# A four-layer encoder step with three attention kinds and gated outputs

A Trainium2 kernel in Tile, and a series of changes to it. Each change is traced through the code, then its result is given.

The kernel runs four layers, of kinds a, b, c and a, over 576 tokens held transposed in SBUF as `xT`, with the operands of the projections split into a high and a low float32r part so that three matmuls form one product. An opening loop loads x and the first weights, `feed` writes the gain-scaled parts and sums squares into `acc`, and `stats` turns that sum into the per-token factor `rr`, which `spread` broadcasts over partitions into `rb`. Each layer projects into PSUM, normalises, transposes through the PE, runs its attention units interleaved with filler units by `mix`, multiplies by a gate from `gates`, and projects back in `out_proj`. TensorE does matmuls and transposes, ScalarE the activations and high parts, VectorE and GpSimd the low parts and elementwise work, and the sync queue the DMAs. Tiles rotate through tagged slots of the pools, and the tile framework derives all waits from the recorded reads and writes.

## The inputs

The reference program's inputs, by name, type and shape:

~~~text
x_prompt: float32 [1, 512, 1024]
x_sample: float32 [1, 64, 1024]
cache_a_k: float32 [2, 1, 256, 8, 128]
cache_a_v: float32 [2, 1, 256, 8, 128]
cache_b_k: float32 [1, 1, 128, 4, 64]
cache_b_v: float32 [1, 1, 128, 4, 64]
cache_c_kv: float32 [1, 1, 256, 256]
cache_c_kr: float32 [1, 1, 256, 32]
a_norm: float32 [2, 1024]
a_w_in: float32 [2, 1024, 4096]
a_q_norm: float32 [2, 128]
a_k_norm: float32 [2, 128]
a_rel_bias: float32 [2, 8, 257]
a_w_out: float32 [2, 1024, 1024]
b_norm: float32 [1, 1024]
b_w_in: float32 [1, 1024, 2560]
b_q_norm: float32 [1, 64]
b_k_norm: float32 [1, 64]
b_sinks: float32 [1, 16]
b_w_out: float32 [1, 1024, 1024]
c_norm: float32 [1, 1024]
c_w_in: float32 [1, 1024, 1824]
c_q_a_norm: float32 [1, 512]
c_w_qb: float32 [1, 512, 1536]
c_kv_a_norm: float32 [1, 256]
c_w_kvb: float32 [1, 256, 2048]
c_q_norm: float32 [1, 96]
c_k_norm: float32 [1, 96]
c_w_out: float32 [1, 1024, 1024]
~~~

## The kernel

This version passes the check below. Parts that the changes do not touch are left out, as marked.

~~~python
from contextlib import ExitStack
import numpy as np
import concourse.bass as bass
import concourse.tile as tile
from concourse import mybir
from concourse._compat import with_exitstack
F32 = mybir.dt.float32
F32R = mybir.dt.float32r
BF16 = mybir.dt.bfloat16
I32 = mybir.dt.int32
AF = mybir.ActivationFunctionType
ALU = mybir.AluOpType
AX = mybir.AxisListType.X
PSUM = bass.MemoryType.PSUM
D = 1024
KD = 8
SEQ = 512
DEC = 64
TOK = SEQ + DEC
PAST = 256
EPS = 1e-6
NEG = -1e30
WS = 4
QB = 4
QSB = 3
GP = {0: [2], 1: [3], 2: [4], 4: [5], 7: [6]}
POST = (6, 7)
CT = (7,)
WB = 8
BQ = 2
TT = [(0, 128), (128, 128), (256, 128), (384, 128), (512, 64)]
HALF = TOK // 2
WT = 2 * TOK + DEC
@with_exitstack
def encoder_step(ctx: ExitStack, tc: tile.TileContext, I, O):
    nc = tc.nc
    V, S, G, PE = nc.vector, nc.scalar, nc.gpsimd, nc.tensor
    ld = nc.sync.dma_start
    const = ctx.enter_context(tc.tile_pool(name="const", bufs=1))
    big = ctx.enter_context(tc.tile_pool(name="big", bufs=1))
    ogp = ctx.enter_context(tc.tile_pool(name="ogp", bufs=1))
    wp = ctx.enter_context(tc.tile_pool(name="wp", bufs=WB))
    work = ctx.enter_context(tc.tile_pool(name="work", bufs=2))
    tiny = ctx.enter_context(tc.tile_pool(name="tiny", bufs=6))
    ps = ctx.enter_context(tc.tile_pool(name="ps", bufs=2, space=PSUM))
    def sb(n, tag, bufs=None, dt=F32, pool=work):
        return pool.tile([128, n], dt, tag=tag, name=tag, bufs=bufs)
    def ps_mm():
        return ps.tile([128, 512], F32, tag="mm", name="mm", bufs=3)
    def ps_any(i):
        return ps_mm() if i % 5 < 3 else ps_s()
    def ps_s():
        return ps.tile([128, 512], F32, tag="s", name="s", bufs=2)
    def ps_t():
        return ps.tile([128, 512], F32, tag="t", name="t", bufs=2)
    def ps_o():
        return ps.tile([128, 512], F32, tag="o", name="o", bufs=1)
    def v3(ap, n):
        return ap.rearrange("p (a b) -> p a b", b=n)
    def v4(ap, m, n):
        return ap.rearrange("p (a b c) -> p a b c", b=m, c=n)
    def bc(ap, *shape):
        return ap.to_broadcast(list(shape))
    ident = sb(128, "ident", pool=const)
# ... lines 65 to 67 left out
    der = sb(32, "der", pool=const)
    mhalf = sb(1, "mhalf", pool=const)
    V.memset(mhalf, -0.5)
    half = [sb(512, f"half{i}", pool=const) for i in range(2)]
    exz = sb(512, "exz", pool=const)
    for z in half:
        G.memset(z[DEC:], 0.0)
    G.memset(exz, 0.0)
    turn = [0]
    def rows_of(tn):
        if tn == 128:
            return sb(512, "qs", QSB)
        turn[0] ^= 1
        return half[turn[0]]
    ones = sb(128, "ones", pool=const)
    V.memset(ones, 1.0)
    rb = sb(TOK, "rb", pool=const)
    rr = sb(5, "rr", pool=const)
    ep = sb(5, "ep", pool=const)
    late = [None]
    weng = [V]
    def load_x(pool, src):
        xs = []
        for k in range(KD):
            xk = sb(TOK, f"x{k}", pool=pool)
            late[0] = ld(xk, src[128 * k : 128 * k + 128, :]).ins
            xs.append(xk)
        return xs
    def rstd(ss, tn, n, inv, t=None):
        r = sb(n, "nv", pool=tiny)[:tn]
        e = EPS if t is None else ep[:tn, t : t + 1]
        for lo, hi, f in inv if isinstance(inv, list) else [(0, n, inv)]:
            V.tensor_scalar(out=r[:, lo:hi], in0=ss[:, lo:hi], scalar1=f, scalar2=e, op0=ALU.mult, op1=ALU.add)
        G.tensor_tensor(out=r, in0=r, in1=bc(mhalf[:tn], tn, n), op=ALU.pow)
        return r
    def split(h, l, src, eng=None):
        S.activation(h, src, AF.Copy)
        (eng or G).tensor_tensor(out=l, in0=src, in1=h.bitcast(F32), op=ALU.subtract)
    def load_w(srcs, n, inner=None):
        w = sb(512, "ws", WS, pool=wp)
        c = 0
        for s in srcs:
            if inner:
                ld(v3(w[:, :n], inner), s)
            else:
                m = s.shape[-1]
                ld(w[:, c : c + m], s)
                c += m
        h = sb(512, "wh", dt=F32R, pool=wp)
        l = sb(512, "wl", dt=F32R, pool=wp)
        split(h[:, :n], l[:, :n], w[:, :n], weng[0])
        return h, l
    def load_chunk(w, cols, kn=KD):
        n = sum(c[1] for c in cols)
        return [load_w([w[128 * k : 128 * k + 128, c0 : c0 + cn] for c0, cn in cols], n) for k in range(kn)]
    def load_packed(w, c0, n):
        step = 512 // n
        pieces = []
        for k in range(0, KD, step):
            src = w[128 * k : 128 * (k + step), c0 : c0 + n].rearrange("(a p) c -> p a c", p=128)
            h, l = load_w([src], 512, n)
            pieces += [(h[:, n * i : n * i + n], l[:, n * i : n * i + n]) for i in range(step)]
        return pieces
    def lo_at(t0, nh):
        return nh if t0 == nh - DEC else nh + DEC + t0
    def mm_tok(xT, nh, t0, tn, pieces, n, p=None, c0=0, w0=0):
# ... lines 134 to 153 left out
        return lo
    def tr(out, in_, perm=None):
        PE.transpose(out, in_, perm or ident)
    def pairs_of(tn, n, w, op):
        qs = rows_of(tn) if tn == 128 else sb(512, "qs", QSB)
        pt = v3(ps_t()[:, : n * tn], tn)
        if tn == 128:
            op(v3(qs[:, : n * w], w), slice(0, n))
        else:
            for e in range(2):
                op(v3(qs[64 * e : 64 * e + 64, : n * w // 2], w), slice(e, n, 2))
        return qs, pt, 128 // tn
    def hl_evac(dst_h, dst_l, src):
        S.activation(dst_h, src, AF.Copy)
        V.tensor_tensor(out=dst_l, in0=src, in1=dst_h.bitcast(F32), op=ALU.subtract)
    def new_acc(pool):
        acc = sb(5 * 128, "acc", pool=pool)
        V.memset(acc[:, TOK:], 1.0)
        return acc
    def feed(k, xk, g, xT, pool, eng, acc):
        S.activation(xT[:, k, :TOK], xk, AF.Copy, scale=g[:, k : k + 1])
        V.scalar_tensor_tensor(out=xT[:, k, TOK + DEC :], in0=xk, scalar=g[:, k : k + 1], in1=xT[:, k, :TOK].bitcast(F32),
                               op0=ALU.mult, op1=ALU.subtract)
        S.activation(xT[:, k, TOK : TOK + DEC], xT[:, k, 2 * TOK :].bitcast(F32), AF.Copy)
        if k == 0:
            S.activation(acc[:, :TOK], xk, AF.Square, scale=1.0 / 32)
        else:
            sq = sb(TOK, "xsq", 2, pool=pool)
            S.activation(sq, xk, AF.Square, scale=1.0 / 32)
            eng.tensor_tensor(out=acc[:, :TOK], in0=acc[:, :TOK], in1=sq, op=ALU.add)
    def stats(pool, acc):
        pt = ps_t()
        for t in range(5):
            PE.matmul(pt[:, 2 * t : 2 * t + 2], acc[:, 128 * t : 128 * t + 128], ones[:, 0:2], start=True, stop=True)
        ve = sb(5, "ve", pool=tiny)
        V.tensor_scalar(out=ve, in0=v3(pt[:, :10], 2)[:, :, 0], scalar1=EPS, scalar2=None, op0=ALU.add)
        end = V.tensor_scalar(out=ep, in0=ve, scalar1=EPS, scalar2=None, op0=ALU.mult)
        G.tensor_tensor(out=rr, in0=ve, in1=bc(mhalf, 128, 5), op=ALU.pow)
        return end.ins
    def spread():
        for (a, b, ts) in ((0, SEQ, range(4)), (SEQ, TOK, (4,))):
            dg = sb(512, "ex", 4)
            for i, t in enumerate(ts):
                V.tensor_scalar(out=dg[:, 128 * i : 128 * i + 128], in0=ident, scalar1=rr[:, t : t + 1], scalar2=None, op0=ALU.mult)
            pb = ps_t()[:, : b - a]
            PE.matmul(pb, ones, dg[:, : b - a], start=True, stop=True)
            S.activation(rb[:, a:b], pb, AF.Copy)
    def og_tiles():
        pairs = [v3(sb(2 * TOK, f"o{b}", pool=ogp), TOK) for b in range(KD // 2)]
        return [p[:, m] for p in pairs for m in range(2)], pairs
    def big_xT():
        return v3(big.tile([128, KD * WT], F32R, tag="T", name="T"), WT)
    def gates(xT, w, c0, ogs, done=None):
        st = []
        def half(m, og, hf):
            if not st:
                st.append(load_packed(w, c0, 128 * len(ogs)))
            pieces = st[0]
            cs = slice(hf * HALF, hf * HALF + HALF)
            ls = slice(TOK + DEC + cs.start, TOK + DEC + cs.stop)
            p = ps_mm()[:, :HALF]
            for k, (h, l) in enumerate(pieces):
                wh = h[:, m * 128 : m * 128 + 128]
                wl = l[:, m * 128 : m * 128 + 128]
                PE.matmul(p, wh, xT[:, k, cs], start=(k == 0), stop=False)
                PE.matmul(p, wh, xT[:, k, ls], start=False, stop=False)
                PE.matmul(p, wl, xT[:, k, cs], start=False, stop=(k == KD - 1))
            zt = v3(sb(TOK, "sq", 2), HALF)
            z, th = zt[:, 0, :], zt[:, 1, :]
            V.tensor_tensor(out=z, in0=p, in1=rb[:, cs], op=ALU.mult)
            S.activation(th, z, AF.Tanh, scale=0.5)
            g = th if done else og[:, cs]
            V.scalar_tensor_tensor(out=g, in0=th, scalar=1.0, in1=z, op0=ALU.add, op1=ALU.mult)
            if done:
                G.tensor_tensor(out=og[:, cs], in0=og[:, cs], in1=g, op=ALU.mult)
            if done and hf == 1:
                done(m)
        return [lambda m=m, og=og, hf=hf: half(m, og, hf) for m, og in enumerate(ogs) for hf in range(2)]
    def run(units):
        for u in units:
            u()
    def mix(main, fill):
        n, f = len(main), 0
        for i, u in enumerate(main):
            u()
            while f < len(fill) * (i + 1) // n:
                fill[f]()
                f += 1
    def split_o(oT, b, src):
        S.activation(oT[:, b, :TOK], src, AF.Copy)
        (V if b % 2 == 0 else G).tensor_tensor(out=oT[:, b, TOK:], in0=src, in1=oT[:, b, :TOK].bitcast(F32), op=ALU.subtract)
# ... lines 245 to 261 left out
    def o_evac(dst, o_ps, has_gate=False):
        if has_gate:
            V.scalar_tensor_tensor(out=dst, in0=o_ps, scalar=0.5, in1=dst, op0=ALU.mult, op1=ALU.mult)
        else:
            S.activation(dst, o_ps, AF.Copy, scale=0.5)
    def layer_a(li, xT, first=None):
        w = I["a_w_in"][li]
        with tc.tile_pool(name=f"la{li}", bufs=1, reuse_waits="tile") as lp:
# ... lines 270 to 274 left out
                def unit(t, t0, tn):
                    if not st:
                        st.append(load_chunk(w, [(2048 + 512 * pp, 512)]))
                    if pp not in vs:
                        vs[pp] = v3(sb(5 * 512, "v", 2, pool=lp), 512)
                        G.memset(vs[pp][DEC:, 4, :], 0.0)
                    vt = vs[pp]
                    p = mm_tok(xT, TOK, t0, tn, st[0], 512, ps_any(t) if pieces else None)
                    S.activation(vt[:tn, t, :], p, AF.Copy, scale=rr[:tn, t : t + 1])
                    ld(O["av"][li, t0 : t0 + tn, 512 * pp : 512 * pp + 512], vt[:tn, t, :])
                return [lambda t=t, t0=t0, tn=tn: unit(t, t0, tn) for t, (t0, tn) in enumerate(TT)]
            def qk_units(pr):
                st = []
                def unit(t, t0, tn):
# ... lines 289 to 298 left out
                    r = rstd(ss, tn, 4, 1.0 / 128, t)
                    def put(out, js):
                        V.tensor_tensor(out=out, in0=v3(p, 128)[:, js], in1=bc(r[:, js].unsqueeze(2), tn, out.shape[1], 128), op=ALU.mult)
                    qs, pt, n = pairs_of(tn, 4, 128, put)
# ... lines 303 to 319 left out
            def softmax_tail(e, tot, rows):
                ri = sb(1, "ri", pool=tiny)[:rows]
                V.reciprocal(ri, tot)
                V.tensor_scalar(out=e, in0=e, scalar1=ri, scalar2=None, op0=ALU.mult)
            R = I["a_rel"]
            def attn_units(pr):
                h0 = 2 * pr
                v0 = 256 * (pr % 2)
                st = {}
                def soft(s, bias, n, ex=None):
                    nm = sb(1, "nm", pool=tiny)
                    tot = sb(1, "tot", pool=tiny)
                    if ex is None:
                        ex = sb(512, "ex", 4)[:, :n]
                    V.tensor_tensor_reduce(out=ex, in0=s, in1=bias, scale=-1.0, scalar=1e38,
                                           op0=ALU.add, op1=ALU.min, accum_out=nm)
                    S.activation(ex, ex, AF.Exp, bias=nm, scale=-1.0, accum_out=tot)
                    softmax_tail(ex, tot, 128)
                    return ex
# ... lines 339 to 366 left out
                def sample():
# ... lines 368 to 373 left out
                    for e in range(2):
                        src = R[li, h0 + e]
                        ld(bs[64 * e : 64 * e + 64], bass.AP(tensor=src.tensor, offset=src.offset + 192, ap=[[1, 64], [1, 320]]))
                    s = ps_s()[:, :320]
                    for e in range(2):
# ... lines 379 to 381 left out
                    soft(s, bs, 320, exz[:, :320])
                    pt = v3(ps_t(), 128)
                    for c in range(3):
                        tr(pt[:, c, :], exz[:, 128 * c : 128 * c + 128], flip2)
                    pts = v3(sb(512, "pts", 2), 128)
                    S.activation(pts[:, 0:3, :], pt[:, 0:3, :], AF.Copy)
# ... lines 388 to 397 left out
            def gate(pr, done=lambda m: None):
                return gates(xT, w, 3072 + 256 * pr, ogs[2 * pr : 2 * pr + 2], done)
            run(v_units(0, first))
            u = qk_units(0)
            u[0]()
            weng[0] = V
            run(u[1:])
            spread()
            for p in range(4):
                fill = []
# ... lines 408 to 415 left out
    def copy_caches(anchor):
        with tc.issue_after(anchor.ins):
            for la in range(2):
                ld(O["ak_c"][la], I["cache_a_k"][la, 0].rearrange("t h d -> t (h d)"))
                ld(O["av_c"][la], I["cache_a_v"][la, 0].rearrange("t h d -> t (h d)"))
            for nm in ("k", "v"):
                ld(O[f"b{nm}_c"], I[f"cache_b_{nm}"][0, 0, 64:].rearrange("t h d -> t (h d)"))
    def layer_b(xT):
        w = I["b_w_in"][0]
        with tc.tile_pool(name="lb", bufs=1, reuse_waits="tile") as lp:
            qg, kg = der[:, 2:3], par[:, 6:7]
            sk, sks, nsk, nsks = par[:, 8:24], par[:, 24:32], der[:, 8:24], der[:, 24:32]
            ogs, pairs = og_tiles()
            def rsb(n, tag, bufs=1):
                return sb(n, tag, bufs, dt=F32R, pool=lp)
            kh, kl = [v3(rsb(4 * SEQ, f"k{i}"), SEQ) for i in range(2)]
            kch, kcl = [v3(rsb(4 * 192, f"kc{i}"), 192) for i in range(2)]
            vt = v3(sb(5 * 256, "v", pool=lp), 256)
            G.memset(vt[DEC:, 4, :], 0.0)
            vc = sb(256, "vc", pool=lp)
            ld(vc, I["cache_b_v"][0, 0].rearrange("t h d -> t (h d)"))
            kst = v3(sb(512, "ex", 4), 128)
            with tc.issue_after(late[0]):
                for e in range(2):
                    ld(kst[64 * e : 64 * e + 64], I["cache_bkT"].rearrange("h p t -> p h t"))
            split(kch[:, :, :128], kcl[:, :, :128], kst)
            def hl(h, l, src, g):
                S.activation(h, src, AF.Copy, scale=g)
                V.scalar_tensor_tensor(out=l, in0=src, scalar=g, in1=h.bitcast(F32), op0=ALU.mult, op1=ALU.subtract)
            pieces = load_chunk(w, [(1024, 512)])
            for t, (t0, tn) in enumerate(TT):
                p = mm_tok(xT, TOK, t0, tn, pieces, 512)
                sq = sb(512, "sq", 2)[:tn, :256]
                S.activation(sq, p[:, :256], AF.Square)
                S.activation(vt[:tn, t, :], p[:, 256:], AF.Copy, scale=rr[:tn, t : t + 1])
                ss = sb(4, "nss", pool=tiny)[:tn]
                V.tensor_reduce(out=ss, in_=v3(sq, 64), axis=AX, op=ALU.add)
                r = rstd(ss, tn, 4, 1.0 / 64, t)
                qs = rows_of(tn)
                for d in range(2):
                    V.tensor_tensor(out=v4(qs[:tn], 2, 64)[:, :, d, :], in0=v3(p[:, :256], 64), in1=bc(r.unsqueeze(2), tn, 4, 64), op=ALU.mult)
                pt = v3(ps_t(), 128)
                for j in range(4):
                    tr(pt[:, j, :], qs[:, j * 128 : j * 128 + 128])
                if t < 4:
                    dh, dl = kh[:, :, t0 : t0 + tn], kl[:, :, t0 : t0 + tn]
                else:
                    dh, dl = kch[:, :, 128:], kcl[:, :, 128:]
                hl(dh, dl, pt[:, :, :tn], kg)
                if t > 2:
                    o0 = t0 - 384
                    ld(O["bv"][o0 : o0 + tn], vt[:tn, t, :])
                    st = v3(sb(512, "ex", 4), 128)[:64, :, :tn]
                    V.tensor_scalar(out=st, in0=pt[:64, :, :tn], scalar1=kg[:64], scalar2=None, op0=ALU.mult)
                    ld(O["bkT"].rearrange("h p t -> p h t")[:, :, o0 : o0 + tn], st)
            qTs = {}
            def q_units(g):
                w_ = []
                def unit(t, t0, tn):
                    if not w_:
                        w_.append(load_packed(w, g * 256, 256))
                        qTs[g] = v4(rsb(4 * SEQ, "q", BQ), 2, SEQ), v4(rsb(256, "qm", BQ), 2, DEC)
                    q, qm = qTs[g]
                    p = mm_tok(xT, TOK, t0, tn, w_[0], 256)
                    sq = sb(512, "sq", 2)[:tn, :256]
                    S.activation(sq, p, AF.Square)
                    ss = sb(4, "nss", pool=tiny)[:tn]
                    V.tensor_reduce(out=ss, in_=v3(sq, 64), axis=AX, op=ALU.add)
                    r = rstd(ss, tn, 4, 1.0 / 64, t)
                    def put(out, js):
                        i0, n = (js.start, 2) if js.step else (0, 4)
                        src, f = (p, r) if n == 4 else (p[:, 128 * i0 : 128 * i0 + 128], r[:, 2 * i0 : 2 * i0 + 2])
                        V.tensor_tensor(out=out.rearrange("p a (b c) -> p (a b) c", c=64), in0=v3(src, 64),
                                        in1=bc(f.unsqueeze(2), tn, n, 64), op=ALU.mult)
                    qs, pt, n = pairs_of(tn, 2, 128, put)
                    for i in range(2 // n):
                        tr(pt[:, i * n : i * n + n, :], qs[:, i * 128 : i * 128 + 128])
                    for e in range(2):
                        a, b = slice(64 * e, 64 * e + 64), slice(64 - 64 * e, 128 - 64 * e)
                        dst = q[:, e, :, t0 : t0 + tn] if t < 4 else qm[:, :, e, :]
                        S.activation(dst[a], pt[a, :, :tn], AF.Copy, scale=qg[a])
                        V.scalar_tensor_tensor(out=dst[b], in0=pt[a, :, :tn], scalar=qg[a], in1=dst[a].bitcast(F32),
                                               op0=ALU.mult, op1=ALU.subtract)
                return [lambda t=t, t0=t0, tn=tn: unit(t, t0, tn) for t, (t0, tn) in enumerate(TT)]
            def sink_tail(nm, sums, sinks, n):
                d = sb(n, "sd", pool=tiny)
                V.tensor_tensor(out=d, in0=nm, in1=sinks, op=ALU.add)
                e4 = sb(n, "se", pool=tiny)
                S.activation(e4, d, AF.Exp)
                V.tensor_tensor(out=d, in0=e4, in1=sums, op=ALU.add)
                ri = sb(n, "ri", pool=tiny)
                V.reciprocal(ri, d)
                return ri
            def attn_units(g):
                st = {}
                def head(t):
# ... lines 512 to 522 left out
                    sums = sb(4, "tot", pool=tiny)
                    exs = [v3(sb(512, "ex", 4), 256) for _ in range(2)]
                    ss = [v3(ps_s(), 256) for _ in range(2)]
                    for e in range(2):
# ... lines 527 to 531 left out
                    for e in range(2):
                        for j in range(2):
                            i = 2 * j + e
                            ex = exs[e][:, j, :nk]
                            V.tensor_tensor_reduce(out=ex, in0=ss[e][:, j, :nk], in1=biases[e][:, j, 256 - nk :], scale=-1.0,
                                                   scalar=nsk[:, 4 * g + i : 4 * g + i + 1], op0=ALU.add, op1=ALU.min,
                                                   accum_out=nm[:, i : i + 1])
                            S.activation(ex, ex, AF.Exp, bias=nm[:, i : i + 1], scale=-1.0, accum_out=sums[:, i : i + 1])
                    ri = sink_tail(nm, sums, sk[:, 4 * g : 4 * g + 4], 4)
                    for i in range(4):
# ... lines 542 to 544 left out
                    for c in range(nk // 128):
                        pt = v4(ps_t(), 2, 128)
                        for e in range(2):
                            for j in range(2):
                                tr(pt[:, e, j, :], exs[e][:, j, 128 * c : 128 * c + 128])
                        pts = v4(sb(512, "pb", 5, pool=lp), 2, 128)
                        if c == 0:
# ... lines 552 to 559 left out
                        def pv(u, c, e):
                            b0, tiles = st[u]
                            return PE.matmul(po[64 * e : 64 * e + 64, u % 2], vt[:, b0 + c, 64 * g : 64 * g + 64], tiles[c][:, e],
                                             start=(c == len(tiles) - 1), stop=(c == 0))
# ... lines 564 to 568 left out
                def sample():
# ... lines 570 to 575 left out
                    exf = v3(exz, 256)
                    ex = exf[:, :, :192]
                    for j in range(2):
                        qt = qm[:, j].rearrange("p e q -> p (e q)")
                        PE.matmul(s[:, j, :], qt, kch[:, g, :], start=True, stop=False)
                        PE.matmul(s[:, j, :], qt, kcl[:, g, :], start=False, stop=True)
                    for j in range(2):
                        V.tensor_tensor_reduce(out=ex[:, j, :], in0=s[:, j, :], in1=bs[:, j, :], scale=-1.0,
                                               scalar=nsks[:, 2 * g + j : 2 * g + j + 1], op0=ALU.add, op1=ALU.min,
                                               accum_out=nm[:, j : j + 1])
                        S.activation(ex[:, j, :], ex[:, j, :], AF.Exp, bias=nm[:, j : j + 1], scale=-1.0, accum_out=sums[:, j : j + 1])
                    ri = sink_tail(nm, sums, sks[:, 2 * g : 2 * g + 2], 2)
                    for j in range(2):
                        V.tensor_scalar(out=ex[:, j, :], in0=ex[:, j, :], scalar1=ri[:, j : j + 1], scalar2=None, op0=ALU.mult)
                    pt = v4(ps_t(), 2, 128)
                    for j in range(2):
                        for c in range(2):
                            tr(pt[:, c, j, :], exf[:, j, 128 * c : 128 * c + 128])
                    pts = v4(sb(512, "pts", 2), 2, 128)
                    S.activation(pts, pt, AF.Copy)
                    po = v3(ps_o()[:, :128], 64)
                    for e in range(2):
                        r = slice(64 * e, 64 * e + 64)
                        PE.matmul(po[r], vc[:, 64 * g : 64 * g + 64], pts[:, 0, :, r], start=True, stop=False)
                    for e in range(2):
                        r = slice(64 * e, 64 * e + 64)
                        PE.matmul(po[r], vt[:, 4, 64 * g : 64 * g + 64], pts[:, 1, :, r], start=False, stop=True)
                    for j in range(2):
                        o_evac(ogs[2 * g + j][:, SEQ:], po[:, j, :])
                return [lambda t=t: head(t) for t in range(4)] + [sample]
            def gate(g, done=lambda m: None):
                return gates(xT, w, 1536 + 256 * g, ogs[2 * g : 2 * g + 2], done)
            G.memset(v3(exz, 256)[:, :, 192:], 0.0)
            run(q_units(0))
            spread()
            for g in range(4):
                fill = q_units(g + 1) if g < 3 else []
                if g > 0:
                    fill += gate(g - 1)
                mix(attn_units(g), fill)
            weng[0] = V
        return ogs, lambda split: gate(3, lambda m: split(6 + m))
        return ogs, lambda split: gate(3, lambda m: split(6 + m))
    def layer_c(xT):
        w = I["c_w_in"][0]
        with tc.tile_pool(name="lc", bufs=1, reuse_waits="tile") as lp:
            early = [sb(512, "ex", 4) for _ in range(3)]
            qag = early[2]
            ld(qag, I["c_q_a_norm"].to_broadcast([128, 512]))
            kvg = early[0][:, :256]
            ld(kvg, I["c_kv_a_norm"].to_broadcast([128, 256]))
            qgc = der[:, 3:4]
            cs = v3(sb(512, "sq", 2)[:, :160], 32)
            sn_ = v3(sb(512, "sq", 2)[:, :160], 32)
            for tab, nm in ((cs, "rope_cos"), (sn_, "rope_sin")):
                ld(tab[:, 0:4], I[nm][:SEQ].rearrange("(t p) c -> p t c", p=128))
                ld(tab[:64, 4], I[nm][SEQ:])
            tabs = {}
            for nm in ("c_q_norm", "c_k_norm"):
# ... lines 635 to 642 left out
                for (sl, rows) in ((slice(0, 4), 128), (slice(4, 5), 64)):
                    n = sl.stop - sl.start
                    V.tensor_tensor(out=ta[:rows, sl], in0=cs[:rows, sl], in1=bc(gb[:rows].unsqueeze(1), rows, n, 32), op=ALU.mult)
                    for a, b in ((0, 16), (16, 0)):
                        V.tensor_tensor(out=tb[:rows, sl, a : a + 16], in0=sn_[:rows, sl, a : a + 16],
                                        in1=bc(gb[:rows, b : b + 16].unsqueeze(1), rows, n, 16), op=ALU.mult)
                tabs[nm] = (ta, tb)
            def rope(out, y, tab, t, tn, n, E=G):
                ta, tb = tab
                t1 = v3(sb(128, "r1", 1)[:tn, : 32 * n], 32)
                t2 = v3(sb(128, "r2", 1)[:tn, : 32 * n], 32)
                E.tensor_tensor(out=t1, in0=y, in1=bc(ta[:tn, t].unsqueeze(1), tn, n, 32), op=ALU.mult)
                for a, b in ((0, 16), (16, 0)):
                    E.tensor_tensor(out=t2[:, :, a : a + 16], in0=y[:, :, b : b + 16],
                                    in1=bc(tb[:tn, t, a : a + 16].unsqueeze(1), tn, n, 16), op=ALU.mult)
                E.tensor_tensor(out=out, in0=t1, in1=t2, op=ALU.add)
            lat = sb(8 * TOK + 4 * 832, "lat", dt=F32R, pool=lp)
            cq = v3(lat[:, : 4 * 2 * TOK], 2 * TOK)
            NK = 832
            ckv = v3(lat[:, 8 * TOK : 8 * TOK + 4 * NK], 2 * NK)
            kslot = [v3(sb(2 * NK, f"k{j}", pool=lp), NK) for j in range(2)]
            vslot = [v3(sb(7 * 128, f"v{j}", pool=lp), 128) for j in range(2)]
            for v_ in vslot:
                G.memset(v_[DEC:, 6, :], 0.0)
            krz = sb(32, "krz", pool=lp)
            G.memset(krz[DEC:], 0.0)
            G.memset(exz[:, 320:384], 0.0)
            pieces = load_chunk(w, [(0, 512)])
            for t, (t0, tn) in enumerate(TT):
                p = mm_tok(xT, TOK, t0, tn, pieces, 512)
                ss = sb(1, "nss", pool=tiny)[:tn]
                junk = sb(512, "sq", 2)[:tn]
                S.activation(junk, p, AF.Square, accum_out=ss)
                r = rstd(ss, tn, 1, 1.0 / 512, t)
                def put(out, js):
                    V.scalar_tensor_tensor(out=out, in0=v3(p, 128)[:, js], scalar=r, in1=v3(qag, 128)[:tn, js], op0=ALU.mult, op1=ALU.mult)
                c, pt, n = pairs_of(tn, 4, 128, put)
                for i in range(4 // n):
                    tr(pt[:, i * n : i * n + n, :], c[:, i * 128 : i * 128 + 128])
                l0 = lo_at(t0, TOK)
                hl_evac(cq[:, :, t0 : t0 + tn], cq[:, :, l0 : l0 + tn], pt[:, :, :tn])
            pieces = load_chunk(w, [(512, 288)])
            for t, (t0, tn) in enumerate(TT):
                p = mm_tok(xT, TOK, t0, tn, pieces, 288)
                ss = sb(2, "nss", pool=tiny)[:tn]
                junk = sb(512, "sq", 2)[:tn]
                S.activation(junk[:, :256], p[:, :256], AF.Square, accum_out=ss[:, 0:1])
                S.activation(junk[:, 256:288], p[:, 256:], AF.Square, accum_out=ss[:, 1:2])
                r = rstd(ss, tn, 2, [(0, 1, 1.0 / 256), (1, 2, 1.0 / 32)], t)
                cf = rows_of(tn)[:, :256]
                c = cf[:tn]
                V.scalar_tensor_tensor(out=c, in0=p[:, :256], scalar=r[:, 0:1], in1=kvg[:tn], op0=ALU.mult, op1=ALU.mult)
                y = sb(32, "y", 2)[:tn]
                V.tensor_scalar(out=y, in0=p[:, 256:], scalar1=r[:, 1:2], scalar2=None, op0=ALU.mult)
                kt = t if t < 4 else 6
                krf = sb(32, "kr", 2) if tn == 128 else krz
                kr = krf[:tn]
                rope(kr.unsqueeze(1), y.unsqueeze(1), tabs["c_k_norm"], t, tn, 1)
                ld(O["ckv"][t0 : t0 + tn], c)
                ld(O["ckr"][t0 : t0 + tn], kr)
                pt = v3(ps_t(), 128)
                for j in range(2):
                    tr(pt[:, j, :], cf[:, j * 128 : j * 128 + 128])
                tr(pt[:32, 2, :], krf)
                k0 = 128 * kt
                V.tensor_copy(kslot[0][64:96, 0, k0 : k0 + tn], pt[:32, 2, :tn])
                l0 = lo_at(k0, NK)
                S.activation(ckv[:, :, k0 : k0 + tn], pt[:, 0:2, :tn], AF.Copy)
                V.tensor_tensor(out=ckv[:, :, l0 : l0 + tn], in0=pt[:, 0:2, :tn],
                                in1=ckv[:, :, k0 : k0 + tn].bitcast(F32), op=ALU.subtract)
            cst = v3(sb(512, "sq", 2)[:, :512], 256)
            copy_caches(ld(cst, I["cache_ckvT"].rearrange("(k p) t -> p k t", p=128)))
            l0 = lo_at(SEQ, NK)
            split(ckv[:, :, 512:768], ckv[:, :, l0 : l0 + PAST], cst)
            ld(kslot[0][64:96, 0, 512:768], I["cache_ckrT"])
            for j, e in ((0, 1), (1, 0), (1, 1)):
                V.tensor_copy(kslot[j][64:96, e, :], kslot[0][64:96, 0, :])
            def q_units(g):
                st = {}
                def unit(t, t0, tn):
                    if not st:
                        st["w"] = load_chunk(I["c_w_qb"][0], [(384 * g, 384)], 4)
                        st["q"] = qs_[2 * g], qs_[2 * g + 1] = [v3(sb(2 * TOK, "q", QB, pool=lp), TOK) for _ in range(2)]
                    pieces, qT = st["w"], st["q"]
                    p = mm_tok(cq, TOK, t0, tn, pieces, 384)
                    rawf = rows_of(tn)[:, :384]
                    raw = rawf[:tn]
                    S.activation(raw, p, AF.Copy)
                    sq = sb(512, "sq", 2)[:tn, :384]
                    S.activation(sq, p, AF.Square)
                    ss = sb(8, "nss", pool=tiny)[:tn]
                    V.tensor_reduce(out=ss[:, 0:4], in_=v3(sq, 96)[:, :, :64], axis=AX, op=ALU.add)
                    V.tensor_reduce(out=ss[:, 4:8], in_=v3(sq, 96)[:, :, 64:], axis=AX, op=ALU.add)
                    r = rstd(ss, tn, 8, [(0, 4, 1.0 / 64), (4, 8, 1.0 / 32)])
                    qs = v3(raw, 96)
                    for (a, b, i) in ((0, 64, 0), (64, 96, 4)):
                        (V if a == 0 else G).tensor_tensor(out=qs[:, :, a:b], in0=qs[:, :, a:b], in1=bc(r[:, i : i + 4].unsqueeze(2), tn, 4, b - a), op=ALU.mult)
                    rope(qs[:, :, 64:], qs[:, :, 64:], tabs["c_q_norm"], t, tn, 4)
                    pt = v3(ps_t(), 128)
                    for j in range(4):
                        tr(pt[:96, j, :], v3(rawf, 96)[:, j, :])
                    for j in range(2):
                        S.activation(qT[j][:96, :, t0 : t0 + tn], pt[:96, 2 * j : 2 * j + 2, :tn], AF.Copy, scale=qgc[:96])
                return [lambda t=t, t0=t0, tn=tn: unit(t, t0, tn) for t, (t0, tn) in enumerate(TT)]
            kvw = {}
            def kv_units(pr):
                kT, vt = kslot[pr % 2], vslot[pr % 2]
                def unit(ts, tn):
# ... lines 751 to 758 left out
                    p4 = v4(p, 2, 128)
                    rawf = rows_of(tn)[:, : 128 * n]
                    raw = rawf[:tn]
                    S.activation(v4(raw, 2, 64), p4[:, :, :, :64], AF.Copy)
                    sq = sb(512, "sq", 2)[:tn, : 128 * n]
                    S.activation(sq, raw, AF.Square)
                    S.activation(v4(vt[:tn, ts[0] : ts[0] + n, :].rearrange("p t c -> p (t c)"), 2, 64), p4[:, :, :, 64:], AF.Copy)
                    ss = sb(4, "nss", pool=tiny)[:tn, : 2 * n]
                    V.tensor_reduce(out=ss, in_=v3(sq, 64), axis=AX, op=ALU.add)
                    r = rstd(ss, tn, 2 * n, 1.0 / 64)
                    qs = raw
                    V.tensor_tensor(out=v3(qs, 64), in0=v3(qs, 64), in1=bc(r.unsqueeze(2), tn, 2 * n, 64), op=ALU.mult)
                    ptf = ps_t()
                    pt = ptf[:, : n * tn]
                    for i in range(n):
# ... lines 774 to 797 left out
            def attn_units(blk):
                kT, vt = kslot[blk % 2], vslot[blk % 2]
                tmp, has = og[blk], blk not in POST
                def head(t, e):
# ... lines 802 to 807 left out
                    for c in range(t + 1):
                        tr(pt[:, 128 * c : 128 * c + 128], ex[:, 128 * c : 128 * c + 128])
                    S.activation(pall[e][:, : t + 1, 128 * t : 128 * t + 128], v3(pt, 128), AF.Copy)
                    if e == 1 and t == 3:
# ... lines 812 to 817 left out
                def sample():
# ... lines 819 to 822 left out
                    soft(s, 320, False)
                    pt = v3(ps_t(), 128)
                    for c in range(3):
                        tr(pt[:, c, :], exz[:, 128 * c : 128 * c + 128])
                    pts = v3(sb(512, "pts", 2), 128)
                    S.activation(pts[:, 0:3, :], pt[:, 0:3, :], AF.Copy)
# ... lines 829 to 835 left out
            og, _ = og_tiles()
            spread()
            qs_ = {}
            def gate(b, n=1, done=lambda m: None):
                return gates(xT, w, 800 + 128 * b, og[b : b + n], done if b in POST else None)
# ... lines 841 to 852 left out
    layers = [("a", 0), ("b", 0), ("c", 0), ("a", 1)]
    gains = []
    for kind, li in layers:
        gains.append(sb(KD, f"g{kind}{li}", pool=const))
    def load_gain(i):
        kind, li = layers[i]
        ld(gains[i], I[f"{kind}_normT"][li])
    xT = big_xT()
    first = []
    weng[0] = G
    with tc.tile_pool(name="xp0", bufs=1) as xp:
        load_gain(0)
        for k in range(KD):
            xk = sb(TOK, f"x{k}", pool=xp)
            ld(xk, I["xT"][128 * k : 128 * k + 128, :])
            first.append(load_w([I["a_w_in"][0][128 * k : 128 * k + 128, 2048:2560]], 512))
            if k == 0:
                acc = new_acc(xp)
            feed(k, xk, gains[0], xT, xp, V, acc)
        ld(ident, I["ident"])
        end = stats(xp, acc)
        ld(flip, I["flip"])
        ld(flip2, I["flip2"])
        ld(par, I["par"])
        with tc.issue_after(end):
            for i in range(1, 4):
                load_gain(i)
            for a, b, f in ((0, 2, 128 ** -0.5), (2, 3, 64 ** -0.5), (8, 32, -1.0)):
                V.tensor_scalar(out=der[:, a:b], in0=par[:, a:b], scalar1=f, scalar2=None, op0=ALU.mult)
            V.scalar_tensor_tensor(out=der[:, 3:4], in0=par[:, 3:4], scalar=96 ** -0.5, in1=par[:, 7:8], op0=ALU.mult, op1=ALU.mult)
    dp = ctx.enter_context(tc.tile_pool(name="dp", bufs=1, space=bass.MemoryType.DRAM))
    x_src = I["xT"]
    for i, (kind, li) in enumerate(layers):
        if kind == "a":
            ogs, tail = layer_a(li, xT, first if i == 0 else None)
# ... lines 888 to 891 left out
        x_new = dp.tile([D, TOK], F32, tag=f"xd{i}", name=f"xd{i}") if i < 3 else O["yT"]
        nxt = {}
        with tc.tile_pool(name=f"op{i}", bufs=1, reuse_waits="tile") as op:
            oT = v3(sb(KD * 2 * TOK, "oT", dt=F32R, pool=op), 2 * TOK)
            if i < 3:
                acc = new_acc(op)
            def put(b):
                split_o(oT, b, ogs[b])
            def after(db, hf):
                rows = slice(128 * db, 128 * db + 128)
                if i == 3:
                    cs = slice(hf * HALF, hf * HALF + HALF)
                    ld(x_new[rows, cs], xs[db][:, cs])
                elif hf == 1:
                    if "xT" not in nxt:
                        nxt["xT"] = big_xT()
                    feed(db, xs[db], gains[i + 1], nxt["xT"], op, G, acc)
                    ld(x_new[rows], xs[db])
            units = tail(put)
            after_gate = {"a": (6, 7), "b": (6, 7), "c": CT}[kind]
            mix([lambda b=b: put(b) for b in range(KD) if b not in after_gate], units)
            xs = load_x(op, x_src)
            out_proj(I[f"{kind}_w_out"][li], oT, xs, after)
# ... lines 915 to 918 left out
_OUTS = {
# ... lines 920 to 954 left out
def kernel(**inputs):
# ... lines 956 to 972 left out
    wide = lambda v: np.tile(v, 128 // v.shape[0])
# ... lines 974 to 977 left out
    arrays["par"] = np.concatenate([np.stack(cols, 1), np.tile(sinks, (128, 1)),
# ... lines 979 to 981 left out
    ins = {k[3:]: nc.dram_tensor(k, v.shape, mybir.dt.from_np(v.dtype), kind="ExternalInput").ap() for k, v in arrays.items()}
    outs = {k: nc.dram_tensor(f"out_{k}", s, F32, kind="ExternalOutput").ap() for k, s in _OUTS.items()}
# ... lines 984 to 1011 left out
~~~

## The check

Each version is built for the chip and then run in the instruction-level simulator with its race detector on. The run must end, and the outputs must be finite and agree with the reference within bounds. A version can fail by a data race (a PSUM bank conflict among them), a semaphore race, a deadlock, NaN or inf, wrong values, a read of memory that it has not written, or a refusal by the build. The simulator fills memory that was never written with NaN and refuses most reads of bytes that still belong to an earlier tile. Tile gives a tile its slot at its first write; tiles of one tag take their slots in the order in which the code first writes them, while other ready work may be reordered; a deadlock over slots is found when the kernel is built.

## Change 1, to the kernel above

~~~diff
--- before.py
+++ after.py
@@ -84,6 +84,7 @@
     rb = sb(TOK, "rb", pool=const)
     rr = sb(5, "rr", pool=const)
     ep = sb(5, "ep", pool=const)
+    S.activation(rr[:, 0:1], mhalf, AF.Square)
     late = [None]
     weng = [V]
     def load_x(pool, src):
@@ -865,10 +866,12 @@
         for k in range(KD):
             xk = sb(TOK, f"x{k}", pool=xp)
             ld(xk, I["xT"][128 * k : 128 * k + 128, :])
+            weng[0] = (V, G)[k % 2]
             first.append(load_w([I["a_w_in"][0][128 * k : 128 * k + 128, 2048:2560]], 512))
             if k == 0:
                 acc = new_acc(xp)
             feed(k, xk, gains[0], xT, xp, V, acc)
+        weng[0] = G
         ld(ident, I["ident"])
         end = stats(xp, acc)
         ld(flip, I["flip"])
~~~

The change adds an early `AF.Square` activation from `mhalf` into `rr[:, 0:1]`, alternates `weng[0]` between `V` and `G` for the weight splits of the opening loop, and sets it to `G` afterwards. Two things are to be checked: whether `stats` overwrites that column of `rr` before any reader uses it, and whether `split` leaves the same `wl` contents on whichever engine `weng[0]` names.

`V.memset(mhalf, -0.5)` fills `mhalf` before the added line, which writes 0.25 into column 0 of `rr`. In `stats`, `G.tensor_tensor(out=rr, in0=ve, in1=bc(mhalf, 128, 5), op=ALU.pow)` then writes all 128 by 5 elements. The opening loop calls `ld`, `load_w`, `new_acc` and `feed`, which work on weights, `xT` and `acc`. The layers, with their `scale=rr[:tn, t : t + 1]` copies and `spread`, are called after `end = stats(xp, acc)`. The recorded write-after-write and read-after-write edges keep that order, so 0.25 reaches no reader. `rr` already had its `const` slot, so no byte is added.

In `split`, `l` is `src` minus `h` in fp32, after `S.activation(h, src, AF.Copy)`. All three are `wp` tiles in SBUF at partition 0. The Trainium skill's page "PSUM — Partial Sum Buffer" bars GpSimd from PSUM, where none of the three lies, so both engines may run it. Four calls go to `V`, four to `G`, and eight `wl` tiles fill `WB = 8` slots. Each subtract waits for the same `h`, so the low parts are equal.

Verdict: it passes the check.

Result: the version passed the check.

## Change 2, on top of change 1

~~~diff
--- before.py
+++ after.py
@@ -84,7 +84,6 @@
     rb = sb(TOK, "rb", pool=const)
     rr = sb(5, "rr", pool=const)
     ep = sb(5, "ep", pool=const)
-    S.activation(rr[:, 0:1], mhalf, AF.Square)
     late = [None]
     weng = [V]
     def load_x(pool, src):
~~~

The change removes the early `AF.Square` activation that wrote `rr[:, 0:1]` from `mhalf`, and keeps the alternation of `weng[0]` in the opening loop. Two things are to be checked: whether `stats` writes all five columns of `rr` before any reader, and whether the first activations in `split` and `feed` have their function table active without that earlier instruction.

In `stats` five matmuls fill columns 0 to 9 of `pt`, two per token tile. They read `acc`, 640 columns wide: `feed` writes columns 0 to 575 and `V.memset(acc[:, TOK:], 1.0)` the last 64. `ve` takes the even columns, five of them, and `G.tensor_tensor(out=rr, in0=ve, in1=bc(mhalf, 128, 5), op=ALU.pow)` writes the whole of `rr` on 128 partitions. The readers, `scale=rr[:tn, t : t + 1]` and `spread`, belong to layers called after `end = stats(xp, acc)`, and wait for that write. Column 0 needs no earlier value.

`split` uses `AF.Copy`; `feed` uses `AF.Copy` and `AF.Square`. The Trainium skill's page "ScalarE: Activation LUTs" says that a pass of the compiler back end puts a table load before every activation that needs one. The load therefore precedes whichever activation comes first in the program, and the removed line could at most make it happen earlier. Its input `mhalf` is still written by `V.memset(mhalf, -0.5)` for the powers. Time moves; values do not.

Verdict: it passes the check.

Result: the version passed the check.

## Change 3, on top of change 1

~~~diff
--- before.py
+++ after.py
@@ -608,7 +608,7 @@
                 return gates(xT, w, 1536 + 256 * g, ogs[2 * g : 2 * g + 2], done)
             G.memset(v3(exz, 256)[:, :, 192:], 0.0)
             run(q_units(0))
-            spread()
+            weng[0] = G
             for g in range(4):
                 fill = q_units(g + 1) if g < 3 else []
                 if g > 0:
@@ -675,11 +675,11 @@
                 junk = sb(512, "sq", 2)[:tn]
                 S.activation(junk, p, AF.Square, accum_out=ss)
                 r = rstd(ss, tn, 1, 1.0 / 512, t)
-                def put(out, js):
-                    V.scalar_tensor_tensor(out=out, in0=v3(p, 128)[:, js], scalar=r, in1=v3(qag, 128)[:tn, js], op0=ALU.mult, op1=ALU.mult)
-                c, pt, n = pairs_of(tn, 4, 128, put)
-                for i in range(4 // n):
-                    tr(pt[:, i * n : i * n + n, :], c[:, i * 128 : i * 128 + 128])
+                c = rows_of(tn)
+                V.scalar_tensor_tensor(out=c[:tn], in0=p, scalar=r, in1=qag[:tn], op0=ALU.mult, op1=ALU.mult)
+                pt = v3(ps_t(), 128)
+                for j in range(4):
+                    tr(pt[:, j, :], c[:, j * 128 : j * 128 + 128])
                 l0 = lo_at(t0, TOK)
                 hl_evac(cq[:, :, t0 : t0 + tn], cq[:, :, l0 : l0 + tn], pt[:, :, :tn])
             pieces = load_chunk(w, [(512, 288)])
@@ -711,7 +711,7 @@
                 S.activation(ckv[:, :, k0 : k0 + tn], pt[:, 0:2, :tn], AF.Copy)
                 V.tensor_tensor(out=ckv[:, :, l0 : l0 + tn], in0=pt[:, 0:2, :tn],
                                 in1=ckv[:, :, k0 : k0 + tn].bitcast(F32), op=ALU.subtract)
-            cst = v3(sb(512, "sq", 2)[:, :512], 256)
+            cst = v3(sb(512, "hl", 1), 256)
             copy_caches(ld(cst, I["cache_ckvT"].rearrange("(k p) t -> p k t", p=128)))
             l0 = lo_at(SEQ, NK)
             split(ckv[:, :, 512:768], ckv[:, :, l0 : l0 + PAST], cst)
~~~

The change replaces `spread()` in `layer_b` with `weng[0] = G`, uses `rows_of` and four full transposes for the first projection of `layer_c`, and moves `cst` to a one-buffer tag `hl`. Two things are to be checked: whether `cst` fits the one-buffer `hl` slot, and whether `rb` holds the scales of `layer_b` when its `gates` units read it.

`cst` asks for 512 fp32, 2,048 bytes per partition, in one buffer. One `ld` fills it from `cache_ckvT`, and the two instructions of `split` read it into `ckv`. It holds the same bytes as under `sq`, so this place alters no value. The new `rows_of` tiles are sound as well: at `tn` 64, `G.memset(z[DEC:], 0.0)` keeps the rows below finite.

`spread` fills `rb` from the `rr` of its moment, by `S.activation(rb[:, a:b], pb, AF.Copy)`. `layer_a` calls it while `rr` comes from `stats(xp, acc)` on `I["xT"]`. `layer_b` works on the `xT` that `feed` built from `xs` in the `after` callback of `out_proj`, scaled by the gain but not normalised. Its `V.tensor_tensor(out=z, in0=p, in1=rb[:, cs], op=ALU.mult)` now multiplies each token by the first layer's factor.

`bv` takes `scale=rr[:tn, t : t + 1]` and escapes this. The wrong `z` passes through `AF.Tanh` into `og`, then through `out_proj` into the x of `layer_c` and the last `layer_a`. `ckv`, the last `av` and `yT` are wrong, with every wait in order.

Verdict: it gives wrong values.

Result: the version gave wrong values.

~~~text
output 0 (1, 512, 1024): relative error 2.438e+00 (under 2e-2 is asked for); farthest at (0, 210, 959): 182.70738220214844 for 29.525299072265625
output 1 (1, 64, 1024): relative error 2.602e+00 (under 2e-2 is asked for); farthest at (0, 42, 791): 165.1562042236328 for 31.36554718017578
output 2 (2, 1, 512, 8, 128): relative error 5.568e-01 (under 2e-2 is asked for); farthest at (1, 0, 313, 1, 94): 2.741553783416748 for -7.912496089935303
output 3 (2, 1, 512, 8, 128): relative error 5.537e-01 (under 2e-2 is asked for); farthest at (1, 0, 115, 4, 107): 4.677897930145264 for -6.561943054199219
output 4 (1, 1, 128, 4, 64): relative error 4.398e-06 (under 2e-2 is asked for); farthest at (0, 0, 5, 3, 53): 0.7117049098014832 for 0.7116014957427979
[cut]
~~~
